# A change to a kernel

A Trainium2 kernel in Tile for eight cores. Each change is traced through the code before it is run; then its result is given, and at the end why.

## The inputs

From the reference program:

~~~python
D_MODEL = 1024
BATCH = 1
SEQ = 512
DEPTH = 2
GRID_W = 64
CTX_LEN = 256
N_MIXERS = 2
HGRN_HEAD_DIM = 128
HGRN_HEADS = D_MODEL // HGRN_HEAD_DIM
CHUNK = 64
CONV_WIDTH = 3
D_FF = 4 * D_MODEL
N_REC_LAYERS = (DEPTH + N_MIXERS - 1) // N_MIXERS
N_CONV_LAYERS = DEPTH // N_MIXERS
EPS = 1e-6
kernel_name = 'hybrid_hgrn2_shortconv_dit'
_first_inputs = setup_float32
_narrow_inputs = setup_float32
_drawn_inputs = setup_float32
def setup_float32(seed: int = 0) -> dict:
    key = jax.random.key(0)
    ks = jax.random.split(key, 19)
    nrm = jax.random.normal
    f32 = jnp.float32
    d = D_MODEL
    return {
        'x': nrm(ks[0], (BATCH, SEQ, d), f32),
        'c': nrm(ks[1], (BATCH, d), f32),
        'ctx': nrm(ks[2], (BATCH, CTX_LEN, d), f32),
        'c_ctx': nrm(ks[3], (d,), f32),
        'ada_w': nrm(ks[4], (DEPTH, d, 6 * d), f32) * (0.5 * d ** -0.5),
        'ada_b': 0.02 * nrm(ks[5], (DEPTH, 6 * d), f32),
        'norm1': 1.0 + 0.02 * nrm(ks[6], (DEPTH, d), f32),
        'norm2': 1.0 + 0.02 * nrm(ks[7], (DEPTH, d), f32),
        'norm_f': 1.0 + 0.02 * nrm(ks[8], (d,), f32),
        'mlp_w1': nrm(ks[9], (DEPTH, d, D_FF), f32) * d ** -0.5,
        'mlp_w2': nrm(ks[10], (DEPTH, D_FF, d), f32) * D_FF ** -0.5,
        'hgrn_w_in': nrm(ks[11], (N_REC_LAYERS, d, 5 * d), f32) * d ** -0.5,
        'hgrn_lb': nrm(ks[12], (2, N_REC_LAYERS, d), f32),
        'hgrn_gnorm': 1.0 + 0.02 * nrm(ks[13], (N_REC_LAYERS, d), f32),
        'hgrn_w_out': nrm(ks[14], (N_REC_LAYERS, d, d), f32) * d ** -0.5,
        'conv_w_in': nrm(ks[15], (N_CONV_LAYERS, d, 3 * d), f32) * d ** -0.5,
        'conv_w': nrm(ks[16], (N_CONV_LAYERS, CONV_WIDTH, d), f32) * CONV_WIDTH ** -0.5,
        'conv_b': 0.02 * nrm(ks[17], (N_CONV_LAYERS, d), f32),
        'conv_w_out': nrm(ks[18], (N_CONV_LAYERS, d, d), f32) * d ** -0.5,
    }
def setup_float32(seed=0):
    import zlib
    import numpy as np
    out = dict(_first_inputs(seed))
    spreads = {}
    factors = {}
    for name, (base, spread) in spreads.items():
        noise = np.random.default_rng([zlib.crc32(name.encode()), seed]).standard_normal(out[name].shape)
        drawn = base * np.exp(spread * noise) if base else spread * noise
        out[name] = __import__('jax').numpy.asarray(drawn.astype(out[name].dtype))
    for name, factor in factors.items():
        out[name] = (out[name] * factor).astype(out[name].dtype)
    return out
def setup_float32(seed=0):
    out = dict(_narrow_inputs(seed))
    wider = {'ctx': 12.0,
     'c_ctx': 12.0,
     'norm1': 5.23,
     'norm2': 4.9,
     'norm_f': 3.4,
     'hgrn_gnorm': 12.0,
     'conv_b': 11.34}
    for name, times in wider.items():
        mean = out[name].mean()
        out[name] = (mean + times * (out[name] - mean)).astype(out[name].dtype)
    return out
def setup_float32(seed=0):
    import zlib
    import numpy as np
    out = dict(_drawn_inputs(seed))
    spreads = {}
    factors = {}
    for name, (base, spread) in spreads.items():
        noise = np.random.default_rng([zlib.crc32(name.encode()), seed]).standard_normal(out[name].shape)
        drawn = base * np.exp(spread * noise) if base else spread * noise
        out[name] = __import__('jax').numpy.asarray(drawn.astype(out[name].dtype))
    for name, factor in factors.items():
        out[name] = (out[name] * factor).astype(out[name].dtype)
    return out
def setup_inputs():
    return {k: jnp.asarray(v).astype(jnp.bfloat16) for k, v in setup_float32(0).items()}
~~~

## The kernel

This version passes the check below. Parts that the changes do not touch are left out, as marked.

~~~python
import ml_dtypes
import numpy as np
from concourse import bass, mybir
ALL = ("core_a", "core_b", "hbm")
AF = mybir.ActivationFunctionType
ALU = mybir.AluOpType
BF = mybir.dt.bfloat16
F32 = mybir.dt.float32
I32 = mybir.dt.int32
GROUPS = [list(range(8))]
EPS = 1e-6
STREAMS = ((0, 128), (128, 256), (384, 128))
def constants():
    t, u = np.arange(128)[:, None], np.arange(128)[None, :]
    h = 64 * (u // 64)
    mats = [
        t == u,
        t <= u, t >= u,
        1.0 * (t <= u) - (t <= h + 31), 1.0 * (t >= u) - (t >= h + 32),
        t > u, t < u,
        np.ones((128, 128)),
    ]
    return np.concatenate([np.asarray(m, np.float32) for m in mats], axis=1).astype(ml_dtypes.bfloat16)
def input_shard_spec():
    return {}
def kernel(tc, ins, outs):
# ... lines 27 to 29 left out
    own = bass.ds(pid * 128, 128)
    def gate(dma, on):
        tc.add_manual_dep(
            dma.ins, on.ins.name,
            mybir.DependencyInfo(mybir.DependencyClass.Sync, mybir.DependencyReason.DATA),
            reason="load order",
        )
    with tc.sbuf_pool(name="w", bufs=1) as wp, \
            tc.psum_pool(name="ps", bufs=8) as pp:
        def psum(name, dt=F32, shape=(128, 512)):
            return pp.tile(list(shape), dt, name=name, tag="ps")
        ga_cm = tc.sbuf_pool(name="gla", bufs=1)
        ap = ga_cm.__enter__()
        xt = ap.tile([128, 6, 1024], BF, name="xt")
        xsrc = ins["x"][0].rearrange("(t p) d -> p t d", p=128)
        csrc = ins["ctx"][0].rearrange("(t p) d -> p t d", p=128)
        ada0 = wp.tile([128, 8, 256], BF, name="ada0")
        cst = wp.tile([128, 8, 128], BF, name="cst")
        cc = wp.tile([128, 2, 8], BF, name="cc")
# ... lines 49 to 55 left out
        ident, ones = cst[:, 0, :], cst[:, 7, :]
        RC, RD, RM = (cst[:, 1, :], cst[:, 2, :]), (cst[:, 3, :], cst[:, 4, :]), (cst[:, 5, :], cst[:, 6, :])
        vec = wp.tile([128, 40], BF, name="vec")
        vf = wp.tile([128, 40], F32, name="vf")
# ... lines 60 to 63 left out
        epst = wp.tile([128, 1], F32, name="epst")
        nc.vector.memset(epst[:], EPS)
        zer = wp.tile([128, 64], BF, name="zer")
        nc.vector.memset(zer[:], 0.0)
        cxs = []
        for s, (lo, T) in enumerate(STREAMS):
            cxs.append(wp.tile([128, T // 64, 66], BF, name=f"cx{s}"))
            nc.gpsimd.memset(cxs[s][:], 0.0)
        scs, q1z = [], []
        for d in range(2):
            sc = wp.tile([128, 4, 128], BF, name=f"scs{d}")
            nc.gpsimd.memset(sc[:], 0.0)
            scs.append(sc)
            qz = wp.tile([128, 8, 64], BF, name=f"q1z{d}")
            nc.gpsimd.memset(qz[:], 0.0)
            q1z.append(qz)
        order_cm = tc.manual_schedule(engines={mybir.EngineType.PE})
        order_cm.__enter__()
        hand = tc.manual_schedule(engines={mybir.EngineType.Activation, mybir.EngineType.DVE})
        hand.__enter__()
        ss = wp.tile([128, 6], F32, name="ss")
        rst = wp.tile([128, 6], F32, name="rst")
        hT = ap.tile([128, 8, 768], BF, name="hT")
        def squares(t, act):
            junk = ap.tile([128, 1024], BF, name="junk", bufs=2)
            if act:
                nc.scalar.activation(junk[:], xt[:, t, :], AF.Square, accum_out=ss[:, t:t + 1])
            else:
                nc.vector.scalar_tensor_tensor(out=junk[:], in0=xt[:, t, :], scalar=1.0, in1=xt[:, t, :],
                                               op0=ALU.mult, op1=ALU.mult, accum_out=ss[:, t:t + 1])
        squares(1, False)
        sil_e = wp.tile([128, 16], F32, name="sil_e")
        sil_l = wp.tile([128, 16], F32, name="sil_l")
# ... lines 97 to 99 left out
        sil = wp.tile([128, 8, 2], BF, name="sil")
        nc.vector.tensor_tensor(out=sil[:].rearrange("p k w -> p w k"), in0=cc[:],
                                in1=sil_e[:].rearrange("p (w k) -> p w k", w=2), op=ALU.mult)
        nc.vector.tensor_copy(vf[:, 0:2], vec[:, 0:2])
        def rms(i):
            sl = slice(2 * i, 2 * i + 2)
            nc.scalar.activation(rst[:, sl], ss[:, sl], AF.Ln, scale=1.0 / 1024, bias=epst[:])
            nc.scalar.activation(rst[:, sl], rst[:, sl], AF.Exp, scale=-0.5)
            for t in range(2 * i, 2 * i + 2):
                nc.vector.tensor_scalar(out=xt[:, t, :], in0=xt[:, t, :], scalar1=rst[:, t:t + 1], scalar2=None, op0=ALU.mult)
        def turned(i):
            pts = [psum("pt", dt=BF, shape=(128, 4, 256)) for _ in range(2)]
            for dt in range(8):
                for t in range(2):
                    nc.tensor.transpose(pts[dt // 4][:, dt % 4, 128 * t:128 * t + 128], xt[:, 2 * i + t, 128 * dt:128 * dt + 128], ident)
            return pts
        def modulated(i, pts):
            for dt in range(8):
                o, src, w = hT[:, dt, 256 * i:256 * i + 256], pts[dt // 4][:, dt % 4, :], i // 2
                if dt < 4:
                    nc.scalar.activation(o, src, AF.Identity, scale=am[:, dt, w:w + 1], bias=all1t[:, dt, w:w + 1])
                else:
                    nc.vector.tensor_scalar(out=o, in0=src, scalar1=am[:, dt, w:w + 1], scalar2=all1t[:, dt, w:w + 1],
                                            op0=ALU.mult, op1=ALU.add)
# ... lines 124 to 127 left out
        own1 = wp.tile([128, 2, 2], F32, name="own1")
        own1_i = nc.vector.tensor_tensor(out=own1[:], in0=psa[:], in1=vf[:, 0:2].unsqueeze(2).broadcast_to([128, 2, 2]), op=ALU.add)
        all1 = wp.tile([128, 8, 4], F32, name="all1")
        with tc.collective(replica_groups=GROUPS, shared_outs=[all1[:]], sems=1) as col:
            inc = col.remote_dma_broadcast_einops(all1[:], own1[:].rearrange("p a b -> p (a b)"), remote_sem=col.sems[0], repeat="R p f -> S p R f")
            col.wait_inc(col.sems[0], inc, acquire=[all1[:]])
        all1t = all1[:].rearrange("p r (j w) -> p (r j) w", w=2)
        squares(0, True)
        rms(0)
        pt0 = turned(0)
        squares(2, True)
        squares(3, False)
        am = wp.tile([128, 8, 2], F32, name="am")
        nc.vector.scalar_tensor_tensor(out=am[:], in0=all1t[:, 8:16, :], scalar=1.0,
                                       in1=vec[:, 32:40].unsqueeze(2).broadcast_to([128, 8, 2]), op0=ALU.add, op1=ALU.mult)
        rms(1)
        pt1 = turned(1)
        modulated(0, pt0)
        squares(4, True)
        squares(5, False)
        rms(2)
        pt2 = turned(2)
        modulated(1, pt1)
        modulated(2, pt2)
        hand.__exit__(None, None, None)
        win = wp.tile([128, 8, 5, 128], BF, name="win")
        wsrc = ins["hgrn_w_in"][0].rearrange("(k p) (j n) -> p k j n", p=128, j=5)
        for j in (0, 1, 3, 2, 4):
            gate(nc.sync.dma_start(out=win[:, :, j, :], in_=wsrc[:, :, j, own]), own1_i)
        with nc.allow_non_contiguous_dma("per-partition parameters"):
            for o, i in (
                (vec[:, 2:6], ins["ada_b"][0][bass.ds(pid * 512 + 2048, 512)].rearrange("(j p) -> p j", p=128)),
                (vec[:, 6:12], ins["ada_b"][1][bass.ds(pid * 768, 768)].rearrange("(j p) -> p j", p=128)),
                (vec[:, 12:14].unsqueeze(2), ins["norm1"].rearrange("l (r p) -> p l r", p=128)[:, :, bass.ds(pid, 1)]),
                (vec[:, 14:16].unsqueeze(2), ins["norm2"].rearrange("l (r p) -> p l r", p=128)[:, :, bass.ds(pid, 1)]),
                (vec[:, 16:19].unsqueeze(2), ins["conv_w"][0].rearrange("l (r p) -> p l r", p=128)[:, :, bass.ds(pid, 1)]),
                (vec[:, 19:20], ins["conv_b"][0].rearrange("(r p) -> p r", p=128)[:, bass.ds(pid, 1)]),
                (vec[:, 20:21], ins["hgrn_gnorm"][0].rearrange("(r p) -> p r", p=128)[:, bass.ds(pid, 1)]),
                (vec[:, 21:22], ins["norm_f"].rearrange("(r p) -> p r", p=128)[:, bass.ds(pid, 1)]),
            ):
                nc.sync.dma_start(out=o, in_=i)
        nc.gpsimd.tensor_copy(vf[:, 2:22], vec[:, 2:22])
        adaR = [wp.tile([128, 8, 512], BF, name="adaR0"), wp.tile([128, 8, 768], BF, name="adaR1")]
# ... lines 171 to 176 left out
        taps = wp.tile([128, 3, 128], BF, name="taps")
        for j in range(3):
            nc.gpsimd.tensor_scalar(out=taps[:, j, :], in0=ident, scalar1=vf[:, 16 + j:17 + j], scalar2=None, op0=ALU.mult)
        xo = wp.tile([128, 4, 128], BF, name="xo")
        nc.sync.dma_start(out=xo[:], in_=xsrc[:, :, own])
        held = {}
        def load(name, shape, pairs):
            tl = wp.tile(shape, BF, name=name)
            held[name] = [nc.sync.dma_start(out=o, in_=i) for o, i in pairs(tl)]
            return tl
        wo = load("wo", [128, 8, 128], lambda tl: [(tl[:], ins["hgrn_w_out"][0].rearrange("(k p) n -> p k n", p=128)[:, :, own])])
        def load_mlp(l):
            w1 = load(f"w1_{l}", [128, 8, 512], lambda tl: [
                (tl[:, 4 * i:4 * i + 4, :], ins["mlp_w1"][l].rearrange("(k p) n -> p k n", p=128)[:, 4 * i:4 * i + 4, bass.ds(pid * 512, 512)])
                for i in range(2)])
            w2 = load(f"w2_{l}", [128, 4, 1024], lambda tl: [
                (tl[:, 2 * i:2 * i + 2, :], ins["mlp_w2"][l][bass.ds(pid * 512, 512), :].rearrange("(k p) n -> p k n", p=128)[:, 2 * i:2 * i + 2, :])
                for i in range(2)])
            return w1, w2
        mlp_w = [load_mlp(0)]
        cin = load("cin", [128, 8, 3, 128], lambda tl: [
            (tl[:, :, j, :], ins["conv_w_in"][0].rearrange("(k p) (j n) -> p k j n", p=128, j=3)[:, :, j, own]) for j in range(3)])
        cwo = load("cwo", [128, 8, 128], lambda tl: [(tl[:], ins["conv_w_out"][0].rearrange("(k p) n -> p k n", p=128)[:, :, own])])
        mlp_w.append(load_mlp(1))
        gn = ap.tile([128, 6, 2, 128], BF, name="gn")
        kk = ap.tile([128, 6, 2, 128], BF, name="kk")
        for i in range(3):
            pz = psum("pz", shape=(128, 2, 256))
            for t in range(2):
                tok = slice(256 * i + 128 * t, 256 * i + 128 * t + 128)
                for k in range(8):
                    nc.tensor.matmul(pz[:, t, :], lhsT=hT[:, k, tok], rhs=win[:, k, 0:2, :].rearrange("p j n -> p (j n)"), start=k == 0, stop=k == 7)
            e = ap.tile([128, 2, 256], F32, name="ze", bufs=2)
            nc.scalar.activation(e[:], pz[:], AF.Exp, scale=-1.0)
            g = gn[:, 2 * i:2 * i + 2, :, :].rearrange("p t d n -> p t (d n)")
            nc.scalar.activation(g, e[:], AF.Ln, bias=1.0)
            nc.scalar.activation(e[:], g, AF.Exp, scale=-1.0)
            nc.vector.tensor_scalar(out=kk[:, 2 * i:2 * i + 2, :, :].rearrange("p t d n -> p t (d n)"), in0=e[:],
                                    scalar1=-1.0, scalar2=1.0, op0=ALU.mult, op1=ALU.add)
        def swish(j, name):
            px = psum(name + "x")
            for k in range(8):
                nc.tensor.matmul(px[:], lhsT=win[:, k, j, :], rhs=hT[:, k, 0:512], start=k == 0, stop=k == 7)
            e = ap.tile([128, 512], F32, name=name + "e")
            nc.scalar.activation(e[:], px[:], AF.Exp, scale=-1.0)
            nc.scalar.activation(e[:], e[:], AF.Ln, bias=1.0)
            s = ap.tile([128, 512], BF, name=name + "s")
            nc.scalar.activation(s[:], e[:], AF.Exp, scale=-1.0)
            return px, s
        def swished(px, s, name):
            o = ap.tile([128, 512], BF, name=name + "o")
            nc.vector.tensor_tensor(out=o[:], in0=px[:], in1=s[:], op=ALU.mult)
            return o
        qs = swished(*swish(3, "q"), "q")
        EARLY, LATE = (0, 64), (64, 0)
        ORDER = ([0, 1, 2, 3], [3, 2, 1, 0])
        def decays(d):
# ... lines 234 to 245 left out
            A1 = ap.tile([128, 4, 128], BF, name=f"A1{d}")
            A2 = ap.tile([128, 4, 128], BF, name=f"A2{d}")
            Aq = ap.tile([128, 4, 128], BF, name=f"Aq{d}")
            Ak = ap.tile([128, 4, 128], BF, name=f"Ak{d}")
# ... lines 250 to 253 left out
            dec = ap.tile([128, 2, 4], F32, name=f"dec{d}")
# ... lines 255 to 258 left out
            k1 = ap.tile([128, 4, 128], BF, name=f"k1{d}")
            nc.vector.tensor_tensor(out=k1[:], in0=pkt[:], in1=A2[:], op=ALU.mult)
            ko = ap.tile([128, 4, 64], BF, name=f"ko{d}")
            nc.vector.tensor_tensor(out=ko[:], in0=k1[:, :, early:early + 64], in1=dec[:, 1, :].unsqueeze(2).broadcast_to([128, 4, 64]), op=ALU.mult)
            k2 = ap.tile([128, 4, 128], BF, name=f"k2{d}")
            nc.vector.tensor_tensor(out=k2[:], in0=kk[:, 0:4, d, :], in1=Ak[:], op=ALU.mult)
            q3 = qs[:].rearrange("p (t s) -> p t s", s=128)
            q1 = ap.tile([128, 4, 128], BF, name=f"q1{d}")
# ... lines 267 to 269 left out
            q2 = ap.tile([128, 4, 128], BF, name=f"q2{d}")
# ... lines 271 to 278 left out
        Ec = ap.tile([128, 2, 2, 128], BF, name="Ec")
        nc.scalar.activation(Ec[:], pec[:], AF.Exp, scale=-1.0)
        k2c = ap.tile([128, 2, 2, 128], BF, name="k2c")
        nc.vector.tensor_tensor(out=k2c[:], in0=Ec[:], in1=kk[:, 4:6, :, :].rearrange("p t d n -> p d t n"), op=ALU.mult)
        vT = ap.tile([128, 6, 128], BF, name="vT")
        def values(tiles, name):
            pv = psum(name, shape=(128, len(tiles), 128))
            for i, t in enumerate(tiles):
                for k in range(8):
                    nc.tensor.matmul(pv[:, i, :], lhsT=hT[:, k, 128 * t:128 * t + 128], rhs=win[:, k, 2, :], start=k == 0, stop=k == 7)
            nc.vector.tensor_copy(vT[:, tiles[0]:tiles[-1] + 1, :], pv[:])
# ... lines 290 to 293 left out
        own2 = wp.tile([128, 4], F32, name="own2"), wp.tile([128, 6], F32, name="own2b")
        all2 = wp.tile([128, 8, 4], F32, name="all2"), wp.tile([128, 8, 6], F32, name="all2b")
        fab = [t[:].rearrange("p r j -> p (r j)") for t in all2]
        mods = wp.tile([128, 10], F32, name="mods")
        scl = wp.tile([128, 3], F32, name="scl")
        shf = wp.tile([128, 3, 8], BF, name="shf")
        g2s = wp.tile([128, 2], BF, name="g2s")
        def ada_rest(l):
            n = (4, 6)[l]
            psr = psum(f"psr{l}", shape=(128, n))
            for j in range(n):
                for k in range(8):
                    nc.tensor.matmul(psr[:, j:j + 1], lhsT=adaR[l][:, k, 128 * j:128 * j + 128], rhs=sil[:, k, 0:1], start=k == 0, stop=k == 7)
            r = nc.vector.tensor_tensor(out=own2[l][:], in0=psr[:], in1=vf[:, 2 + 4 * l:6 + 6 * l], op=ALU.add)
            with tc.collective(replica_groups=GROUPS, shared_outs=[all2[l][:]], sems=1) as col:
                inc = col.remote_dma_broadcast_einops(all2[l][:], own2[l][:], remote_sem=col.sems[0], repeat="R p f -> S p R f")
                col.wait_inc(col.sems[0], inc, acquire=[all2[l][:]])
            return r
        def modulations(l):
            nc.vector.tensor_copy(mods[:, 4 * l:4 + 6 * l].unsqueeze(2), fab[l].rearrange("p (j r) -> p j r", r=8)[:, :, bass.ds(pid, 1)])
            for i, j, n in ((0, 2, 14),) if l == 0 else ((1, 5, 13), (2, 8, 15)):
                nc.vector.tensor_scalar(out=scl[:, i:i + 1], in0=mods[:, j:j + 1], scalar1=1.0, scalar2=vf[:, n:n + 1], op0=ALU.add, op1=ALU.mult)
            for i, lo in ((0, 8),) if l == 0 else ((1, 0), (2, 24)):
                nc.vector.tensor_copy(shf[:, i, :], fab[l][:, lo:lo + 8])
            if l == 1:
                nc.vector.tensor_copy(g2s[:, 0:1], mods[:, 9:10])
                nc.vector.tensor_tensor(out=g2s[:, 1:2], in0=mods[:, 9:10], in1=g2s[:, 0:1], op=ALU.subtract)
        def shift_bias(i, w, n, name):
            pb = psum(name, shape=(128, n))
            for j in range(n):
                for k in range(8):
                    nc.tensor.matmul(pb[:, j:j + 1], lhsT=w(k, j), rhs=shf[:, i, k:k + 1], start=k == 0, stop=k == 7)
            b = wp.tile([128, n], F32, name=name + "b")
            nc.vector.tensor_copy(b[:], pb[:])
            return b
        def fill(n):
            pf = psum("fill")
            for _ in range(n):
                nc.tensor.matmul(pf[:], lhsT=ident, rhs=cst[:, 0:4, :].rearrange("p a b -> p (a b)"), start=True, stop=True)
        brow, bias_ps = [None, None], [None, None]
        def mlp_bias(l, ks=range(8)):
            if ks[0] == 0:
                bias_ps[l] = psum("pb", shape=(1, 512))
            for k in ks:
                nc.tensor.matmul(bias_ps[l][:], lhsT=shf[:, 2 * l, k:k + 1], rhs=mlp_w[l][0][:, k, :], start=k == 0, stop=k == 7)
            if ks[-1] == 7:
                brow[l] = wp.tile([1, 512], BF, name=f"brow{l}")
                nc.scalar.activation(brow[l][:], bias_ps[l][:], AF.Copy)
        dve = tc.manual_schedule(engines={mybir.EngineType.DVE})
        dve.__enter__()
        gate(held["w2_0"][0], ada_rest(0))
        gpart = swish(4, "g")
        Sbs, Ss, pus = [], [], []
        for d in range(2):
# ... lines 348 to 350 left out
            for i in range(3):
                t = ORDER[d][i]
                nc.tensor.matmul(pu[:, 1 + i, :], lhsT=dk[d][3][:, t, :], rhs=vT[:, t, :], start=True, stop=True)
            S = ap.tile([128, 4, 128], F32, name=f"S{d}")
            nc.scalar.activation(S[:, 0, :], pu[:, 0, :], AF.Copy)
            Ss.append(S)
            pus.append(pu)
# ... lines 358 to 362 left out
        for d in range(2):
            Sb = ap.tile([128, 4, 128], BF, name=f"Sb{d}")
            nc.gpsimd.tensor_copy(Sb[:], Ss[d][:])
            Sbs.append(Sb)
        for d in range(2):
# ... lines 368 to 370 left out
            for t in range(4):
                for half in range(2):
                    for b in range(2):
                        r = 64 * half + 32 * b
                        cs = slice(64 * half, 64 * half + 64)
                        rhs = q1[:, t, cs] if b == d else q1z[d][:, 2 * t + half, :]
                        nc.tensor.matmul(psc[r:r + 32, t, cs], lhsT=k1[:, t, r:r + 32], rhs=rhs, start=True, stop=True, tile_position=(0, r))
                es, ls = slice(early, early + 64), slice(late, late + 64)
                nc.tensor.matmul(psc[es, t, ls], lhsT=ko[:, t, :], rhs=q1[:, t, ls], start=True, stop=True, tile_position=(0, early))
                nc.tensor.matmul(psc[ls, t, es], lhsT=k1[:, t, ls], rhs=zer[:], start=True, stop=True, tile_position=(0, late))
            nc.vector.copy_predicated(out=scs[d][:], mask=RC[d].bitcast(mybir.dt.uint16).unsqueeze(1).broadcast_to([128, 4, 128]), data=psc[:])
        xT = wp.tile([128, 512], F32, name="xT")
        pxo = psum("pxo", dt=BF, shape=(128, 512))
        for t in range(4):
            nc.tensor.transpose(pxo[:, 128 * t:128 * t + 128], xo[:, t, :], ident)
        nc.scalar.activation(xT[:], pxo[:], AF.Copy)
        ada_rest(1)
        gs = swished(*gpart, "g")
        modulations(0)
        pos = [psum(f"po{s}", shape=(128, T)) for s, (lo, T) in enumerate(STREAMS)]
        chunk = [(s, slice(u, u + 128)) for s, (lo, T) in enumerate(STREAMS) for u in range(0, T, 128)]
        for d in range(2):
            for t, (s, cols) in enumerate(chunk):
                nc.tensor.matmul(pos[s][:, cols], lhsT=vT[:, t, :], rhs=scs[d][:, t, :], start=d == 0 and cols.start == 0, stop=False, skip_group_check=True)
        for t, (s, cols) in enumerate(chunk):
            for d in range(2):
                nc.tensor.matmul(pos[s][:, cols], lhsT=Sbs[d][:, ORDER[d].index(t), :], rhs=dk[d][5][:, t, :], start=False, stop=d == 1, skip_group_check=True)
        ob = wp.tile([128, 512], BF, name="ob")
        for s, (lo, T) in enumerate(STREAMS):
            sl = slice(lo, lo + T)
            osq = ap.tile([128, T], BF, name=f"osq{s}")
            nc.scalar.activation(osq[:], pos[s][:], AF.Square)
            pm = psum("pm", shape=(128, T))
            nc.tensor.matmul(pm[:], lhsT=ones, rhs=osq[:], start=True, stop=True)
            og = ap.tile([128, T], F32, name=f"og{s}")
            nc.vector.scalar_tensor_tensor(out=og[:], in0=pos[s][:], scalar=vf[:, 20:21], in1=gs[:, sl], op0=ALU.mult, op1=ALU.mult)
            ors = ap.tile([128, T], F32, name=f"ors{s}")
            nc.scalar.activation(ors[:], pm[:], AF.Ln, scale=1.0 / 128, bias=epst[:])
            nc.scalar.activation(ors[:], ors[:], AF.Exp, scale=-0.5)
            nc.vector.tensor_tensor(out=ob[:, sl], in0=og[:], in1=ors[:], op=ALU.mult)
        modulations(1)
        dve.__exit__(None, None, None)
        mlp_bias(0, range(0, 5))
        ga_cm.__exit__(None, None, None)
        st_cm = tc.sbuf_pool(name="streams", bufs=1, reuse_waits="tile")
        ap = st_cm.__enter__()
        class Stream:
            def __init__(self, s, lo, T):
                self.s, self.lo, self.T, self.TT, self.G, self.cx = s, lo, T, T // 128, 256 // T, cxs[s]
            def tile(self, shape, dt, name, tag=None):
                return (wp if tag == "full1" else ap).tile(shape, dt, name=f"{name}_{self.s}", tag=f"{tag or name}_{self.s}")
        def exchange(st, pairs, form):
            with tc.collective(replica_groups=GROUPS, shared_outs=[d for d, _, _ in pairs], sems=len(pairs), stream=f"s{st.s}") as col:
                incs = [col.remote_dma_broadcast_einops(d, src, remote_sem=col.sems[i], **{form: pat}) for i, (d, src, pat) in enumerate(pairs)]
                for i, (d, _, _) in enumerate(pairs):
                    col.wait_inc(col.sems[i], incs[i], acquire=[d])
        def gather(st, name, src, tag):
            full = st.tile([128, 8, st.T], BF, name, tag)
            exchange(st, [(full[:], src, "R p f -> S p R f")], "repeat")
            return full
        def linear(ps, w, src):
            n = len(src)
            for k in range(n):
                nc.tensor.matmul(ps, lhsT=w(k), rhs=src[k], start=k == 0, stop=k == n - 1)
        def as_row(cols, name):
            pw = psum(name + "p", shape=(128, 128))
            for i in range(len(cols)):
                nc.tensor.matmul(pw[:], lhsT=cols[i].broadcast_to([128, 128]), rhs=ident, start=i == 0, stop=i == len(cols) - 1)
            row = wp.tile([128, 128], F32, name=name)
            nc.scalar.activation(row[:], pw[:], AF.Copy)
            return row
        def mean_sq(st, cols=128):
            pr = psum("pr", shape=(cols, st.T))
            for i in range(2):
                nc.tensor.matmul(pr[:], lhsT=ones[0:8, 0:cols], rhs=st.allp[:, i * st.T:i * st.T + st.T], start=i == 0, stop=i == 1)
            L = ap.tile([128, st.T], F32, name=f"lnms{st.T}", bufs=2)
            nc.scalar.activation(L[0:cols, :], pr[:], AF.Ln, scale=1.0 / 1024, bias=epst[0:cols, :])
            return L
        def norm_scale(st, i):
            st.hb = st.tile([128, st.T], BF, "hb")
            nc.vector.tensor_scalar(out=st.hb[:], in0=st.x[:], scalar1=scl[:, i:i + 1], scalar2=None, op0=ALU.mult)
            st.sq = st.tile([128, st.T], BF, "sq")
            nc.scalar.activation(st.sq[:], st.x[:], AF.Square)
        def norm_gather(st, i):
            T = st.T
            pss = psum("pss", shape=(1, T))
            nc.tensor.matmul(pss[:], lhsT=ones[:, 0:1], rhs=st.sq[:], start=True, stop=True)
            part = st.tile([1, 2, T], BF, "sspart")
            nc.scalar.activation(part[:, 0, :], pss[:], AF.Copy)
            nc.vector.tensor_tensor(out=part[:, 1, :], in0=pss[:], in1=part[:, 0, :], op=ALU.subtract)
            st.full = st.tile([128, 8, T], BF, f"n{i}", f"full{i % 2}")
            st.allp = st.tile([8, 2 * T], BF, f"n{i}p")
            exchange(st, [(st.full[:], st.hb[:], "R p f -> S p R f"),
                          (st.allp[:], part[:].rearrange("p a t -> p (a t)"), "R p f -> S (R p) f")], "repeat")
        def mlp_up(st, l, lo=0, hi=4):
            T, G, w1 = st.T, st.G, mlp_w[l][0]
            if lo == 0:
                st.hid = st.tile([128, 4, T], BF, "hid")
                L = mean_sq(st, 128 if l == 0 else 1)
                st.srow = st.tile([1, T], BF, "srow")
                nc.scalar.activation(st.srow[:], L[0:1, :], AF.Exp, scale=0.5)
                if l == 0:
                    st.g2r = st.tile([128, T], F32, "g2r")
                    nc.scalar.activation(st.g2r[:], L[:], AF.Exp, scale=-1.0)
                    r = nc.vector.tensor_scalar(out=st.g2r[:], in0=st.g2r[:], scalar1=mods[:, 3:4], scalar2=None, op0=ALU.mult)
                    if st.s < 2:
                        gate(held[("cwo", "w2_1")[st.s]][0], r)
            def finish(ph, f0):
                for g in range(G):
                    nc.tensor.matmul(ph[:, g, :], lhsT=brow[l][:, 128 * (f0 + g):128 * (f0 + g) + 128], rhs=st.srow[:],
                                     start=False, stop=True, skip_group_check=True)
                u = ap.tile([128, G, T], BF, name=f"u{T}", bufs=3)
                nc.scalar.activation(u[:], ph[:], AF.Relu)
                st.last_hid = nc.vector.tensor_tensor(out=st.hid[:, f0:f0 + G, :], in0=u[:], in1=u[:], op=ALU.mult)
            last = None
            for f0 in range(lo, hi, G):
                ph = psum("ph", shape=(128, G, T))
                for g in range(G):
                    f = f0 + g
                    for k in range(8):
                        nc.tensor.matmul(ph[:, g, :], lhsT=w1[:, k, 128 * f:128 * f + 128], rhs=st.full[:, k, :],
                                         start=k == 0 and g == 0, stop=False, skip_group_check=True)
                if last is not None:
                    finish(*last)
                last = (ph, f0)
            finish(*last)
        def mlp_down(st, lo=0, hi=8):
            T, G, w2, hid = st.T, st.G, mlp_w[0][1], st.hid
            if lo == 0:
                st.part = st.tile([128, 8, T], BF, "part")
            step = 4 if lo == 0 and hi >= 4 else G
            d0 = lo
            while d0 < hi:
                n = max(min(step, hi - d0), G)
                pys = [psum("py", shape=(128, G, T)) for _ in range(n // G)]
                for ks in ((0, 1, 2), (3,)):
                    for i in range(n):
                        dt = d0 + i
                        for k in ks:
                            nc.tensor.matmul(pys[i // G][:, i % G, :], lhsT=w2[:, k, 128 * dt:128 * dt + 128], rhs=hid[:, k, :],
                                             start=k == 0 and i % G == 0, stop=k == 3, skip_group_check=True)
                for i, py in enumerate(pys):
                    o = st.part[:, d0 + i * G:d0 + i * G + G, :]
                    if i % 2 == (d0 // G % 2 if n == G else 0):
                        nc.scalar.activation(o, py[:], AF.Copy)
                    else:
                        nc.vector.tensor_copy(o, py[:])
                d0 += n
            if hi == 8:
                send_parts(st)
        def send_parts(st):
            st.recv = st.tile([128, 8, st.T], BF, "recv")
            exchange(st, [(st.recv[:], st.part[:], "R p S f -> S p R f")], "rearrange")
        def mlp_last(st, ts):
            w2, hid = mlp_w[1][1], st.hid
            if ts[0] == 0:
                st.part = st.tile([128, 8, st.T], BF, "part")
                pc = psum("pcol", shape=(128, st.TT))
                for t in range(st.TT):
                    for i in range(2):
                        nc.tensor.matmul(pc[:, t:t + 1], lhsT=st.allp[:, i * st.T + 128 * t:i * st.T + 128 * t + 128], rhs=ones[0:8, 0:1], start=i == 0, stop=i == 1)
                st.r2 = st.tile([128, st.TT], F32, "r2")
                nc.scalar.activation(st.r2[:], pc[:], AF.Ln, scale=1.0 / 1024, bias=epst[:])
                nc.scalar.activation(st.r2[:], st.r2[:], AF.Exp, scale=-1.0)
            part = st.part[:].rearrange("p r (t n) -> p r t n", n=128)
            for t in ts:
                pys = [psum("pyl", shape=(128, 4, 128)) for _ in range(2)]
                for ks in ((0, 1, 2), (3,)):
                    for h in range(2):
                        for k in ks:
                            nc.tensor.matmul(pys[h][:].rearrange("p r n -> p (r n)"), lhsT=hid[:, k, 128 * t:128 * t + 128],
                                             rhs=w2[:, k, 512 * h:512 * h + 512], start=k == 0, stop=k == 3)
                nc.scalar.activation(part[:, 0:4, t, :], pys[0][:], AF.Copy)
                nc.vector.tensor_copy(part[:, 4:8, t, :], pys[1][:])
            if ts[-1] == st.TT - 1:
                send_parts(st)
        def residual(st, ps, g, name):
            n = st.tile([128, st.T], F32, name)
            nc.vector.scalar_tensor_tensor(out=n[:], in0=ps, scalar=g, in1=st.x[:], op0=ALU.mult, op1=ALU.add)
            st.x = n
        def wout(st):
            py = psum("pyo", shape=(128, st.T))
            linear(py[:], lambda k: wo[:, k, :], [st.of[:, k, :] for k in range(8)])
            st.x = xT[:, st.lo:st.lo + st.T]
            residual(st, py[:], mods[:, 0:1], "x1")
            norm_scale(st, 0)
        def reduced(st):
            px = psum("px", shape=(128, st.T))
            linear(px[:], lambda k: ident, [st.recv[:, k, :] for k in range(8)])
            n = st.tile([128, st.T], F32, "x2")
            nc.vector.tensor_tensor(out=n[:], in0=px[:], in1=st.g2r[:], op=ALU.mult)
            nc.vector.tensor_tensor(out=n[:], in0=n[:], in1=st.x[:], op=ALU.add)
            st.x = n
            norm_scale(st, 1)
        def conv(st):
            T = st.T
            L = mean_sq(st)
            r = ap.tile([128, T], F32, name=f"r{T}", bufs=2)
            nc.scalar.activation(r[:], L[:], AF.Exp, scale=-0.5)
            us = [None] * 3
            for j in (2, 1, 0):
                pj = psum("pj", shape=(128, T))
                linear(pj[:], lambda k: cin[:, k, j, :], [st.full[:, k, :] for k in range(8)])
                us[j] = ap.tile([128, T], F32, name=f"cu{j}{T}")
                nc.vector.tensor_tensor(out=us[j][:], in0=pj[:], in1=r[:], op=ALU.mult)
            for j in (2, 0):
                nc.scalar.activation(us[j][:], us[j][:], AF.Identity, bias=bcv[:, j:j + 1])
            R = T // 64
            v3 = lambda t: t.rearrange("p (r w) -> p r w", w=64)
            cx = st.cx
            nc.vector.scalar_tensor_tensor(out=cx[:, :, 1:65], in0=v3(us[1][:]), scalar=bcv[:, 1:2], in1=v3(us[2][:]), op0=ALU.add, op1=ALU.mult)
            py = psum("pcv", shape=(128, R, 64))
            for j in range(3):
                nc.tensor.matmul(py[:], lhsT=taps[:, j, :], rhs=cx[:, :, j:j + 64], start=j == 0, stop=j == 2)
            z = st.tile([128, T], BF, "cz")
            nc.vector.scalar_tensor_tensor(out=v3(z[:]), in0=py[:], scalar=vf[:, 19:20], in1=v3(us[0][:]), op0=ALU.add, op1=ALU.mult)
            st.zf = gather(st, "zf", z[:], "full2")
        def conv_out(st):
            py = psum("pyo", shape=(128, st.T))
            linear(py[:], lambda k: cwo[:, k, :], [st.zf[:, k, :] for k in range(8)])
            residual(st, py[:], mods[:, 6:7], "x3")
            norm_scale(st, 2)
            st.x3 = st.tile([128, 2, st.T], BF, "x3b")
            nc.scalar.activation(st.x3[:, 0, :], st.x[:], AF.Copy)
            nc.vector.tensor_tensor(out=st.x3[:, 1, :], in0=st.x[:], in1=st.x3[:, 0, :], op=ALU.subtract)
        def turn(st):
            p3 = psum("p3", shape=(128, st.TT, 128))
            for t in range(st.TT):
                for i in range(2):
                    nc.tensor.matmul(p3[:, t, :], lhsT=st.x3[:, i, 128 * t:128 * t + 128], rhs=ident, start=i == 0, stop=i == 1)
            st.x3T = st.tile([128, st.TT, 128], F32, "x3T")
            nc.scalar.activation(st.x3T[:], p3[:], AF.Copy)
        def fin(st):
            TT = st.TT
            px = psum("pxl", shape=(128, TT, 128))
            linear(px[:].rearrange("p t n -> p (t n)"), lambda k: ident, [st.recv[:, k, :] for k in range(8)])
            x4 = st.tile([128, TT, 128], F32, "x4")
            for t in range(TT):
                nc.vector.scalar_tensor_tensor(out=x4[:, t, :], in0=px[:, t, :], scalar=st.r2[:, t:t + 1], in1=g2row[:], op0=ALU.mult, op1=ALU.mult)
            nc.vector.tensor_tensor(out=x4[:], in0=x4[:], in1=st.x3T[:], op=ALU.add)
            y = st.tile([128, TT, 65], F32, "y")
            for t in range(TT):
                junk = ap.tile([128, 128], F32, name="junk4", bufs=2)
                nc.scalar.activation(junk[:], x4[:, t, :], AF.Square, accum_out=y[:, t, 64:65])
            nc.vector.tensor_tensor(out=y[:, :, 0:64].bitcast(BF), in0=x4[:], in1=nfrow[:].unsqueeze(1).broadcast_to([128, TT, 128]), op=ALU.mult)
            full = st.tile([128, 8, TT, 65], F32, "yfull")
            exchange(st, [(full[:].rearrange("p r t n -> p r (t n)"), y[:].rearrange("p t n -> p (t n)"), "R p f -> S p R f")], "repeat")
            sst = st.tile([128, TT], F32, "sst")
            nc.vector.tensor_reduce(out=sst[:], in_=full[:, :, :, 64:65].rearrange("p r t o -> p t (r o)"), axis=mybir.AxisListType.X, op=ALU.add)
            nc.scalar.activation(sst[:], sst[:], AF.Ln, scale=1.0 / 1024, bias=epst[:])
            nc.scalar.activation(sst[:], sst[:], AF.Exp, scale=-0.5)
            res = st.tile([128, TT, 8, 128], BF, "res")
            for t in range(TT):
                src = full[:, :, t, 0:64].bitcast(BF)
                nc.scalar.activation(res[:, t, 0:3, :], src[:, 0:3, :], AF.Copy, scale=sst[:, t:t + 1])
                nc.vector.tensor_scalar(out=res[:, t, 3:8, :], in0=src[:, 3:8, :], scalar1=sst[:, t:t + 1], scalar2=None, op0=ALU.mult)
                nc.sync.dma_start(out=out[0, st.lo + 128 * t:st.lo + 128 * t + 128, :], in_=res[:, t, :, :].rearrange("p r f -> p (r f)"))
        a, b, c = (Stream(i, *v) for i, v in enumerate(STREAMS))
        with tc.high_priority():
            for st in (a, b, c):
                st.of = gather(st, "of", ob[:, st.lo:st.lo + st.T], "full1")
        wout(a)
        mlp_bias(0, range(5, 8))
        wout(b)
        norm_gather(a, 0)
        wout(c)
        norm_gather(b, 0)
        fill(3)
        mlp_up(a, 0)
        norm_gather(c, 0)
        mlp_down(a)
        g2row = as_row([g2s[:, 0:1], g2s[:, 1:2]], "g2row")
        nfrow = as_row([vec[:, 21:22]], "nfrow")
        mlp_up(b, 0)
        bcv = shift_bias(1, lambda k, j: cin[:, k, j, :], 3, "bcv")
        reduced(a)
        mlp_down(b, 0, 4)
        norm_gather(a, 1)
        mlp_down(b, 4, 6)
        conv(a)
        mlp_down(b, 6, 8)
        mlp_up(c, 0)
        fill(2)
        conv_out(a)
        reduced(b)
        mlp_down(c, 0, 4)
        norm_gather(a, 2)
        norm_gather(b, 1)
        mlp_down(c, 4, 8)
        mlp_bias(1)
        conv(b)
        mlp_up(a, 1)
        reduced(c)
        turn(a)
        mlp_last(a, [0])
        norm_gather(c, 1)
        conv_out(b)
        fill(2)
        conv(c)
        norm_gather(b, 2)
        fin(a)
        fill(2)
        mlp_up(b, 1)
        conv_out(c)
        turn(b)
        mlp_last(b, [0])
        norm_gather(c, 2)
        mlp_last(b, [1])
        mlp_up(c, 1)
        turn(c)
        mlp_last(c, [0])
        fin(b)
        fill(2)
        fin(c)
        order_cm.__exit__(None, None, None)
        st_cm.__exit__(None, None, None)
~~~

## The check

Each version is built for the chip and then run in the instruction-level simulator with its race detector on. The run must end, and the outputs must be finite and agree with the reference within bounds. A version can fail by a data race, a semaphore race, a deadlock, NaN or inf, wrong values, a read of memory that it has not written, or a refusal by the build. The simulator fills memory that was never written with NaN and refuses most reads of bytes that still belong to an earlier tile. Tile gives a tile its slot at its first write; tiles of one tag take their slots in the order in which the code first writes them, while other ready work may be reordered; a deadlock over slots is found when the kernel is built. The race detector takes semaphore waits and drains, with what follows from them, as order. Queue order serves between TensorE's matmuls and transposes, except in the row-tile case below; on another engine it does not order a compute instruction's write after an earlier compute instruction's read, whatever the distance. It also counts as data races, when nothing orders them, two engines on one PSUM bank and 32-partition quadrant, reads included; two matmuls from different row tiles of one tiling mode into one bank and quadrant; and two Pool instructions in which different Q7 cores both read or both write the same 16 partitions, the cores being counted from each operand's start partition. A wait on an engine's compute instruction covers its earlier compute instructions. Most reads of SBUF or PSUM bytes last written under another tensor's name are refused, padding included.

## Change 1, to the kernel above

~~~diff
--- before.py
+++ after.py
@@ -79,6 +79,8 @@
             q1z.append(qz)
         order_cm = tc.manual_schedule(engines={mybir.EngineType.PE})
         order_cm.__enter__()
+        win = wp.tile([128, 8, 5, 128], BF, name="win")
+        wsrc = ins["hgrn_w_in"][0].rearrange("(k p) (j n) -> p k j n", p=128, j=5)
         hand = tc.manual_schedule(engines={mybir.EngineType.Activation, mybir.EngineType.DVE})
         hand.__enter__()
         ss = wp.tile([128, 6], F32, name="ss")
@@ -101,6 +103,13 @@
         nc.vector.tensor_tensor(out=sil[:].rearrange("p k w -> p w k"), in0=cc[:],
                                 in1=sil_e[:].rearrange("p (w k) -> p w k", w=2), op=ALU.mult)
         nc.vector.tensor_copy(vf[:, 0:2], vec[:, 0:2])
+        def project(i):
+            pz = psum("pz", shape=(128, 2, 256))
+            for t in range(2):
+                tok = slice(256 * i + 128 * t, 256 * i + 128 * t + 128)
+                for k in range(8):
+                    nc.tensor.matmul(pz[:, t, :], lhsT=hT[:, k, tok], rhs=win[:, k, 0:2, :].rearrange("p j n -> p (j n)"), start=k == 0, stop=k == 7)
+            return pz
         def rms(i):
             sl = slice(2 * i, 2 * i + 2)
             nc.scalar.activation(rst[:, sl], ss[:, sl], AF.Ln, scale=1.0 / 1024, bias=epst[:])
@@ -141,8 +150,11 @@
         nc.vector.scalar_tensor_tensor(out=am[:], in0=all1t[:, 8:16, :], scalar=1.0,
                                        in1=vec[:, 32:40].unsqueeze(2).broadcast_to([128, 8, 2]), op0=ALU.add, op1=ALU.mult)
         rms(1)
+        for j in (0, 1, 3, 2, 4):
+            gate(nc.sync.dma_start(out=win[:, :, j, :], in_=wsrc[:, :, j, own]), own1_i)
         pt1 = turned(1)
         modulated(0, pt0)
+        pz0 = project(0)
         squares(4, True)
         squares(5, False)
         rms(2)
@@ -150,10 +162,6 @@
         modulated(1, pt1)
         modulated(2, pt2)
         hand.__exit__(None, None, None)
-        win = wp.tile([128, 8, 5, 128], BF, name="win")
-        wsrc = ins["hgrn_w_in"][0].rearrange("(k p) (j n) -> p k j n", p=128, j=5)
-        for j in (0, 1, 3, 2, 4):
-            gate(nc.sync.dma_start(out=win[:, :, j, :], in_=wsrc[:, :, j, own]), own1_i)
         with nc.allow_non_contiguous_dma("per-partition parameters"):
             for o, i in (
                 (vec[:, 2:6], ins["ada_b"][0][bass.ds(pid * 512 + 2048, 512)].rearrange("(j p) -> p j", p=128)),
@@ -201,11 +209,7 @@
         gn = ap.tile([128, 6, 2, 128], BF, name="gn")
         kk = ap.tile([128, 6, 2, 128], BF, name="kk")
         for i in range(3):
-            pz = psum("pz", shape=(128, 2, 256))
-            for t in range(2):
-                tok = slice(256 * i + 128 * t, 256 * i + 128 * t + 128)
-                for k in range(8):
-                    nc.tensor.matmul(pz[:, t, :], lhsT=hT[:, k, tok], rhs=win[:, k, 0:2, :].rearrange("p j n -> p (j n)"), start=k == 0, stop=k == 7)
+            pz = pz0 if i == 0 else project(i)
             e = ap.tile([128, 2, 256], F32, name="ze", bufs=2)
             nc.scalar.activation(e[:], pz[:], AF.Exp, scale=-1.0)
             g = gn[:, 2 * i:2 * i + 2, :, :].rearrange("p t d n -> p t (d n)")
@@ -341,7 +345,6 @@
                 nc.scalar.activation(brow[l][:], bias_ps[l][:], AF.Copy)
         dve = tc.manual_schedule(engines={mybir.EngineType.DVE})
         dve.__enter__()
-        gate(held["w2_0"][0], ada_rest(0))
         gpart = swish(4, "g")
         Sbs, Ss, pus = [], [], []
         for d in range(2):
@@ -384,9 +387,8 @@
         for t in range(4):
             nc.tensor.transpose(pxo[:, 128 * t:128 * t + 128], xo[:, t, :], ident)
         nc.scalar.activation(xT[:], pxo[:], AF.Copy)
-        ada_rest(1)
+        ada_rest(0)
         gs = swished(*gpart, "g")
-        modulations(0)
         pos = [psum(f"po{s}", shape=(128, T)) for s, (lo, T) in enumerate(STREAMS)]
         chunk = [(s, slice(u, u + 128)) for s, (lo, T) in enumerate(STREAMS) for u in range(0, T, 128)]
         for d in range(2):
@@ -408,7 +410,7 @@
             nc.scalar.activation(ors[:], pm[:], AF.Ln, scale=1.0 / 128, bias=epst[:])
             nc.scalar.activation(ors[:], ors[:], AF.Exp, scale=-0.5)
             nc.vector.tensor_tensor(out=ob[:, sl], in0=og[:], in1=ors[:], op=ALU.mult)
-        modulations(1)
+        modulations(0)
         dve.__exit__(None, None, None)
         mlp_bias(0, range(0, 5))
         ga_cm.__exit__(None, None, None)
@@ -441,8 +443,7 @@
             return row
         def mean_sq(st, cols=128):
             pr = psum("pr", shape=(cols, st.T))
-            for i in range(2):
-                nc.tensor.matmul(pr[:], lhsT=ones[0:8, 0:cols], rhs=st.allp[:, i * st.T:i * st.T + st.T], start=i == 0, stop=i == 1)
+            nc.tensor.matmul(pr[:], lhsT=ones[0:8, 0:cols], rhs=st.allp[:], start=True, stop=True)
             L = ap.tile([128, st.T], F32, name=f"lnms{st.T}", bufs=2)
             nc.scalar.activation(L[0:cols, :], pr[:], AF.Ln, scale=1.0 / 1024, bias=epst[0:cols, :])
             return L
@@ -455,13 +456,12 @@
             T = st.T
             pss = psum("pss", shape=(1, T))
             nc.tensor.matmul(pss[:], lhsT=ones[:, 0:1], rhs=st.sq[:], start=True, stop=True)
-            part = st.tile([1, 2, T], BF, "sspart")
-            nc.scalar.activation(part[:, 0, :], pss[:], AF.Copy)
-            nc.vector.tensor_tensor(out=part[:, 1, :], in0=pss[:], in1=part[:, 0, :], op=ALU.subtract)
+            part = st.tile([1, T], BF, "sspart")
+            nc.scalar.activation(part[:], pss[:], AF.Copy)
             st.full = st.tile([128, 8, T], BF, f"n{i}", f"full{i % 2}")
-            st.allp = st.tile([8, 2 * T], BF, f"n{i}p")
+            st.allp = st.tile([8, T], BF, f"n{i}p")
             exchange(st, [(st.full[:], st.hb[:], "R p f -> S p R f"),
-                          (st.allp[:], part[:].rearrange("p a t -> p (a t)"), "R p f -> S (R p) f")], "repeat")
+                          (st.allp[:], part[:], "R p f -> S (R p) f")], "repeat")
         def mlp_up(st, l, lo=0, hi=4):
             T, G, w1 = st.T, st.G, mlp_w[l][0]
             if lo == 0:
@@ -474,7 +474,7 @@
                     nc.scalar.activation(st.g2r[:], L[:], AF.Exp, scale=-1.0)
                     r = nc.vector.tensor_scalar(out=st.g2r[:], in0=st.g2r[:], scalar1=mods[:, 3:4], scalar2=None, op0=ALU.mult)
                     if st.s < 2:
-                        gate(held[("cwo", "w2_1")[st.s]][0], r)
+                        gate(held[("cin", "cwo")[st.s]][0], r)
             def finish(ph, f0):
                 for g in range(G):
                     nc.tensor.matmul(ph[:, g, :], lhsT=brow[l][:, 128 * (f0 + g):128 * (f0 + g) + 128], rhs=st.srow[:],
@@ -521,14 +521,13 @@
         def send_parts(st):
             st.recv = st.tile([128, 8, st.T], BF, "recv")
             exchange(st, [(st.recv[:], st.part[:], "R p S f -> S p R f")], "rearrange")
-        def mlp_last(st, ts):
+        def mlp_last(st, ts, between=None):
             w2, hid = mlp_w[1][1], st.hid
             if ts[0] == 0:
                 st.part = st.tile([128, 8, st.T], BF, "part")
                 pc = psum("pcol", shape=(128, st.TT))
                 for t in range(st.TT):
-                    for i in range(2):
-                        nc.tensor.matmul(pc[:, t:t + 1], lhsT=st.allp[:, i * st.T + 128 * t:i * st.T + 128 * t + 128], rhs=ones[0:8, 0:1], start=i == 0, stop=i == 1)
+                    nc.tensor.matmul(pc[:, t:t + 1], lhsT=st.allp[:, 128 * t:128 * t + 128], rhs=ones[0:8, 0:1], start=True, stop=True)
                 st.r2 = st.tile([128, st.TT], F32, "r2")
                 nc.scalar.activation(st.r2[:], pc[:], AF.Ln, scale=1.0 / 1024, bias=epst[:])
                 nc.scalar.activation(st.r2[:], st.r2[:], AF.Exp, scale=-1.0)
@@ -536,6 +535,8 @@
             for t in ts:
                 pys = [psum("pyl", shape=(128, 4, 128)) for _ in range(2)]
                 for ks in ((0, 1, 2), (3,)):
+                    if between and ks[0] == 3:
+                        between()
                     for h in range(2):
                         for k in ks:
                             nc.tensor.matmul(pys[h][:].rearrange("p r n -> p (r n)"), lhsT=hid[:, k, 128 * t:128 * t + 128],
@@ -562,13 +563,15 @@
             nc.vector.tensor_tensor(out=n[:], in0=n[:], in1=st.x[:], op=ALU.add)
             st.x = n
             norm_scale(st, 1)
-        def conv(st):
+        def conv(st, before_last=None, before_taps=None):
             T = st.T
             L = mean_sq(st)
             r = ap.tile([128, T], F32, name=f"r{T}", bufs=2)
             nc.scalar.activation(r[:], L[:], AF.Exp, scale=-0.5)
             us = [None] * 3
             for j in (2, 1, 0):
+                if j == 0 and before_last:
+                    before_last()
                 pj = psum("pj", shape=(128, T))
                 linear(pj[:], lambda k: cin[:, k, j, :], [st.full[:, k, :] for k in range(8)])
                 us[j] = ap.tile([128, T], F32, name=f"cu{j}{T}")
@@ -578,7 +581,11 @@
             R = T // 64
             v3 = lambda t: t.rearrange("p (r w) -> p r w", w=64)
             cx = st.cx
-            nc.vector.scalar_tensor_tensor(out=cx[:, :, 1:65], in0=v3(us[1][:]), scalar=bcv[:, 1:2], in1=v3(us[2][:]), op0=ALU.add, op1=ALU.mult)
+            r2 = nc.vector.scalar_tensor_tensor(out=cx[:, :, 1:65], in0=v3(us[1][:]), scalar=bcv[:, 1:2], in1=v3(us[2][:]), op0=ALU.add, op1=ALU.mult)
+            if st.s == 0:
+                gate(held["w2_1"][0], r2)
+            if before_taps:
+                before_taps()
             py = psum("pcv", shape=(128, R, 64))
             for j in range(3):
                 nc.tensor.matmul(py[:], lhsT=taps[:, j, :], rhs=cx[:, :, j:j + 64], start=j == 0, stop=j == 2)
@@ -630,56 +637,54 @@
             for st in (a, b, c):
                 st.of = gather(st, "of", ob[:, st.lo:st.lo + st.T], "full1")
         wout(a)
-        mlp_bias(0, range(5, 8))
+        ada_rest(1)
+        modulations(1)
         wout(b)
         norm_gather(a, 0)
         wout(c)
         norm_gather(b, 0)
-        fill(3)
+        mlp_bias(0, range(5, 8))
         mlp_up(a, 0)
         norm_gather(c, 0)
-        mlp_down(a)
         g2row = as_row([g2s[:, 0:1], g2s[:, 1:2]], "g2row")
         nfrow = as_row([vec[:, 21:22]], "nfrow")
+        mlp_down(a)
         mlp_up(b, 0)
         bcv = shift_bias(1, lambda k, j: cin[:, k, j, :], 3, "bcv")
         reduced(a)
         mlp_down(b, 0, 4)
         norm_gather(a, 1)
         mlp_down(b, 4, 6)
-        conv(a)
+        conv(a, None, lambda: mlp_bias(1, range(0, 2)))
         mlp_down(b, 6, 8)
         mlp_up(c, 0)
-        fill(2)
+        mlp_bias(1, range(2, 4))
+        reduced(b)
         conv_out(a)
-        reduced(b)
         mlp_down(c, 0, 4)
+        norm_gather(b, 1)
+        mlp_bias(1, range(4, 6))
         norm_gather(a, 2)
-        norm_gather(b, 1)
         mlp_down(c, 4, 8)
-        mlp_bias(1)
+        mlp_bias(1, range(6, 8))
         conv(b)
         mlp_up(a, 1)
         reduced(c)
         turn(a)
-        mlp_last(a, [0])
-        norm_gather(c, 1)
+        mlp_last(a, [0], lambda: norm_gather(c, 1))
         conv_out(b)
-        fill(2)
-        conv(c)
-        norm_gather(b, 2)
+        conv(c, lambda: norm_gather(b, 2))
         fin(a)
-        fill(2)
+        fill(1)
         mlp_up(b, 1)
         conv_out(c)
         turn(b)
-        mlp_last(b, [0])
-        norm_gather(c, 2)
+        mlp_last(b, [0], lambda: norm_gather(c, 2))
         mlp_last(b, [1])
         mlp_up(c, 1)
         turn(c)
+        fin(b)
         mlp_last(c, [0])
-        fin(b)
         fill(2)
         fin(c)
         order_cm.__exit__(None, None, None)
~~~

### Trace

1. Hunks in order.
 - `win`/`wsrc` are created before `hand`.
 - `project(i)` is defined with the old `pz` body.
 - The five win DMAs move to after `rms(1)`, and `pz0 = project(0)` follows `modulated(0)`.
 - The gla loop uses `pz0` for i=0.
 - `ada_rest(0)` moves to after `xT`, losing the gate on `w2_0`. `modulations(0)` ends the DVE block. `ada_rest(1)` and `modulations(1)` move to after `wout(a)`.
 - `mean_sq`, `norm_gather` and `mlp_last` carry one bf16 row: `part` [1,T], `allp` [8,T].
 - Gates become cin on a's `r`, cwo on b's `r`, w2_1 on conv(a)'s `r2`.
 - `mlp_last` and `conv` gain callbacks.
 - The closing sequence is reordered, `mlp_bias` is split and fills are trimmed.

2. Early projection. Does `project(0)` read `hT` or `win` before they are written? It reads `hT[:, k, 0:256]`. `modulated(0, pt0)` wrote `hT[:, dt, 0:256]` for dt 0..7 just above it, four on ScalarE and four on VectorE. `win[:, k, 0:2, :]` comes from DMAs j=0 and j=1, now traced before it. Their gate is `own1_i`, a VectorE add traced earlier whose inputs are `psa` and `vf[:, 0:2]`, neither needing `win`. Later `modulated(1)` and `modulated(2)` write columns 256..767, disjoint from what pz0 reads. Every byte has a writer.

3. PSUM slots there. All tiles use tag `ps`, eight slots. With TensorE in code order, the printed allocations are pt0 (2), pt1 (2), pz0 (1), pt2 (2), plus `psa` in left-out lines. pt0 frees once `modulated(0)` has read it, which project(0) needs anyway. At pt2 the live tiles are pt1, pz0 and pt2: five. pz0 is freed by the Exp after `hand` exits, and nothing inside `hand` waits for that Exp. No cycle. Inside pz the t=1 `start` clears the bank's written bits, but the t=0 group has already stopped; the Trainium skill's PSUM page says bits and not data are cleared, so t=0 survives.

4. `ada_rest(0)` late. The reads are `adaR[0]`, `sil[:, k, 0:1]` and `vf[:, 2:6]`, all in `wp` with earlier writers (the adaR loads are left out, in the same place as before). VectorE order is now: copy_predicated, own2 add, gs, og and ob work, then `modulations(0)`. Does anything before `modulations(0)` need `mods`, `scl` or `shf`? og uses `vf[:, 20:21]` and gs; ob uses ors. No. `mlp_bias(0, range(0, 5))` reads `shf[:, 0, k]`, after it. `wout` reads `mods[:, 0:1]` and `scl[:, 0:1]`, and mods[:, 0:4] comes from l=0. Closed by the order of those lines.

5. `ada_rest(1)` after `wout(a)`. `modulations(1)`, right behind it, writes mods[:, 4:10], scl 1 and 2, shf 1 and 2, and g2s. First readers outside `modulations(1)`: `as_row([g2s...])` after `norm_gather(c, 0)`, `shift_bias(1, ...)` on shf[1], `reduced(a)` on scl[1], `mlp_bias(1, range(0, 2))` on shf[2], `conv_out` on mods[6] and scl[2]. All are later in code. Its operands live in `wp` and PSUM, so the `ap` rebinding and the exit of gla do not touch them. psr is [128,6], and `vf[:, 6:12]` is six wide. The collective now stands after the three `of` exchanges, with its own `sems=1` and own outputs; every core runs the same order, and its send needs only work that precedes its wait.

6. Gates: can a DMA wait on something that needs it? cin[0] waits on `r` in mlp_up(a, 0). That r needs L, from `allp` of norm_gather(a, 0), and mods[3]; the upstream weights, wo and adaR among them, are loaded earlier than cin. Cin's first readers are bcv and conv(a), after mlp_up(b, 0). cwo[0] waits on b's `r`, before which TensorE has mlp_down(a) (w2_0) and the as_row calls. cwo's reader is conv_out(a). w1_1 is first read in conv(a)'s `before_taps`, later than b's `r`. w2_1[0] waits on `r2`, which needs us[1], us[2], bcv; w2_1 is read first in mlp_last(a). The before_taps matmuls need only w1_1, ahead of w2_1. Graph and queue order are both acyclic.

7. The lost gate on w2_0: was it a needed order? `gate` delays a load into a tile of its own name in `wp`; the matmuls in mlp_down carry their own dependence on that DMA. No data order went with it.

8. Sum-of-squares shapes. `part` [1,T] bf16 is written whole by ScalarE from pss [1,T]. "R p f -> S (R p) f" with R=8, p=1 gives [8,T], which matches `allp`. mean_sq: lhsT ones[0:8, 0:cols], rhs [8,T], out [cols,T], one matmul with start and stop. pcol: lhsT allp[:, 128t:128t+128], with t up to 1 for b, ending at 256=T. The low half dropped costs about 2^-9 relative per core's partial sum at most, and half of that after the root. Eight roundings are averaged and the same scale hits a whole token, so the effect lies below ordinary bf16 activations here. Not a value failure by this arithmetic.

9. Split `mlp_bias`. l=0: k 0..4, then 5..7 after norm_gather(b, 0); brow[0] is written when `ks[-1] == 7`, before mlp_up(a, 0). l=1: ranges (0,2), (2,4), (4,6), (6,8); start only at k=0, stop at k=7; brow[1] precedes mlp_up(a, 1). Do foreign matmuls in between clear the bits? A slot is one 2 KiB bank of its own, and first_mm reaches only its own bank. Slots: one is held, leaving seven. In that window mlp_down(b, 6, 8) uses one at a time, mlp_up(c) at most two ph, mlp_down(c, 0, 4) two py, mlp_down(c, 4, 8) one at a time, plus short pcv, pr, px, pss, pyo. It fits.

10. Callbacks. `mlp_last(a, [0], ...)` has one t, so `between` runs once, between k=2 and k=3. norm_gather(c, 1) reads c.sq and c.hb from reduced(c), which stands earlier. norm_gather(c, 2) in mlp_last(b, [0]) follows conv_out(c). norm_gather(b, 2) inside conv(c), before j=0, follows conv_out(b). Their pss takes a separate bank from pys and pj. Is an attribute of the wrong stream rebound? `st` is norm_gather's own parameter; mlp_last(a) keeps a's, conv(c) keeps c.full.

11. Slot reuse after the reorder. full1_c: `of` is read by wout(c) before n1 is written. full0_b: n0 is last read by mlp_up(b, 0), before n2. full0_c: last read by mlp_up(c, 0). hb_a: norm_gather(a, 1) precedes conv_out(a); hb_b: norm_gather(b, 1) precedes conv_out(b). Each later use is preceded in code by the earlier reader, so no slot cycle.

12. fin(b) before mlp_last(c, [0]). b.recv was sent at the end of mlp_last(b, [1]), where `ts[-1] == st.TT - 1` (1 == 1). TensorE stalls for it alike on every core, and no core's send of b waits on c's last part. g2row and nfrow are ready long before.

13. Weighing. No step found a fault. The riskiest new access is TensorE's early read of `hT[:, k, 0:256]` and `win`, closed by `modulated(0, pt0)` and the moved gated DMAs above it. Residual doubt rests on the default-stream collective among the streamed ones and on the single bf16 partial sum. The expectation is that this version will pass.

Verdict before the run: it passes the check (chance of passing: 82 in 100).

### Result

The version passed the check.

## Why change 1 passed

A near version read memory that it had not written, or went out of bounds:

~~~text
concourse.bass_interp.WorkerFailure: Worker process crashed during simulation: 1 (exit code 1), 2 (exit code 1), 3 (exit code 1), 5 (exit code 1), 6 (exit code 1), 7 (exit code 1), 8 (exit code 1)
Worker 1 raised RuntimeError: Attempt to read data for sbuf tensor win_146 (id: 21) accessed memory that's uninitialized
(The other workers' errors are in this exception's `raised`, and on stderr.)
~~~

From that version to this one:

~~~diff
--- before.py
+++ after.py
@@ -151,4 +151,6 @@
                                        in1=vec[:, 32:40].unsqueeze(2).broadcast_to([128, 8, 2]), op0=ALU.add, op1=ALU.mult)
         rms(1)
+        for j in (0, 1, 3, 2, 4):
+            gate(nc.sync.dma_start(out=win[:, :, j, :], in_=wsrc[:, :, j, own]), own1_i)
         pt1 = turned(1)
         modulated(0, pt0)
@@ -161,6 +163,4 @@
         modulated(2, pt2)
         hand.__exit__(None, None, None)
-        for j in (0, 1, 3, 2, 4):
-            gate(nc.sync.dma_start(out=win[:, :, j, :], in_=wsrc[:, :, j, own]), own1_i)
         with nc.allow_non_contiguous_dma("per-partition parameters"):
             for o, i in (
~~~

The change moves the first projection up: `pz0 = project(0)` now stands inside the `hand` block, right after `modulated(0, pt0)`. It multiplies by `win[:, k, 0:2, :]`, so the DMAs that fill `win` must be traced before it. They are: `gate(nc.sync.dma_start(out=win[:, :, j, :], in_=wsrc[:, :, j, own]), own1_i)` moved up with it, to just after `rms(1)`. The gate adds no cycle, because `own1_i` comes from `psa` and `vf[:, 0:2]`, neither of which needs `win`.

In the near version the same five DMAs stood after `hand.__exit__(None, None, None)`, below `project(0)`. Tile derives dependences from accesses in the order in which the code makes them, so those matmuls had no earlier writer to wait for. The run stopped with "sbuf tensor win_146 (id: 21) accessed memory that's uninitialized". The message names the tensor and not the instruction; the matmuls of `project(0)` are the only printed readers above the late loads.

The deciding rule, that a read needs a writer earlier in the code, rests on Tile's dependence tracking and on the message. In the kernel before the change, the loads also stood after `hand.__exit__`, but the first reader, the `pz` loop, came later still.

On a chip. No chip run of this version is shown, and a pass in the simulator leaves that open.

The trace in hindsight. Step 2 decided it: "now traced before it" is what the near version lacks. False steps:
- Step 8, "about 2^-9 relative per core's partial sum at most": bf16 keeps 8 significant bits, so rounding to nearest errs by up to about 2^-8, and by about 2^-9 after the root. The bound is twice what the step gives; its conclusion held in this run.

The same step's "Eight roundings are averaged" is an estimate and is not counted as false; the pass settles that the dropped low half stays within the check's bounds in the simulator.

Step 3 left `psa` to unprinted lines, and step 4 the adaR loads. The pass settles step 13's doubts, the default-stream collective and the single bf16 partial sum, for this check only.

To carry over. When a computation is moved ahead of its old place in a Tile kernel, check that the load of each operand it reads is also traced before it.
